# Retiming the peer phase: low-half split between Pool and Vector, the iota and key loads, and the wait before the gated output projection

A Trainium2 kernel in raw Bass, reviewed for correctness before it was run.

## The reference

~~~python
import jax, jax.numpy as jnp
from jax import lax
import numpy as np
D_MODEL = 1024
BATCH = 1
SEQ = 256
DEPTH = 2
CHUNK = 64
N_MIXERS = 2
POOL_WINDOWS = (2, 4, 8, 16)
POOL_GROUPS = len(POOL_WINDOWS)
POOL_GW = D_MODEL // POOL_GROUPS
N_HEADS = 16
HEAD_DIM = D_MODEL // N_HEADS
LEFT_CHUNKS = 8
BAND_CHUNKS = LEFT_CHUNKS + 1
BAND = BAND_CHUNKS * CHUNK
REL_CLIP = 256
D_FF = 2816
CONV_W = 3
N_A = (DEPTH + 1) // 2
N_B = DEPTH // 2
EPS = 1e-6
def rmsnorm(x, g):
    xf = x.astype(jnp.float32)
    y = xf * lax.rsqrt(jnp.mean(xf * xf, axis=-1, keepdims=True) + EPS)
    return (y * g.astype(jnp.float32)).astype(x.dtype)
def pool_mixer(h, w_pool, b_pool, scale):
    B, S, D = h.shape
    hf = h.astype(jnp.float32)
    csp = jnp.concatenate([jnp.zeros((B, 1, D), jnp.float32), jnp.cumsum(hf, axis=1)], axis=1)
    t = jnp.arange(S)
    outs = []
    for g, w in enumerate(POOL_WINDOWS):
        c = csp[:, :, g * POOL_GW:(g + 1) * POOL_GW]
        upper = c[:, 1:]
        lower = jnp.concatenate([jnp.zeros((B, w - 1, POOL_GW), jnp.float32), c[:, :S - w + 1]], axis=1)
        cnt = jnp.minimum(t + 1, w).astype(jnp.float32)[None, :, None]
        outs.append((upper - lower) / cnt)
    pooled = jnp.concatenate(outs, axis=-1)
    y = (pooled - hf).astype(h.dtype).reshape(B, S, POOL_GROUPS, POOL_GW)
    y = jnp.einsum('bsgc,gcd->bsgd', y, w_pool).reshape(B, S, D) + b_pool
    return y * scale
def head_rmsnorm(x, g):
    xf = x.astype(jnp.float32)
    y = xf * lax.rsqrt(jnp.mean(xf * xf, axis=-1, keepdims=True) + EPS)
    return (y * g.astype(jnp.float32)).astype(x.dtype)
def chunk_attention(h, w_qkv, q_norm, k_norm, rel_table, w_o):
    B, S, D = h.shape
    nc = S // CHUNK
    qkv = h @ w_qkv
    q, k, v = jnp.split(qkv, 3, axis=-1)
    q = head_rmsnorm(q.reshape(B, S, N_HEADS, HEAD_DIM), q_norm)
    k = head_rmsnorm(k.reshape(B, S, N_HEADS, HEAD_DIM), k_norm)
    v = v.reshape(B, S, N_HEADS, HEAD_DIM)
    q = q.reshape(B, nc, CHUNK, N_HEADS, HEAD_DIM)
    pad = jnp.zeros((B, LEFT_CHUNKS, CHUNK, N_HEADS, HEAD_DIM), k.dtype)
    kp = jnp.concatenate([pad, k.reshape(B, nc, CHUNK, N_HEADS, HEAD_DIM)], axis=1)
    vp = jnp.concatenate([pad, v.reshape(B, nc, CHUNK, N_HEADS, HEAD_DIM)], axis=1)
    rel = jnp.arange(CHUNK)[:, None] - jnp.arange(BAND)[None, :] + LEFT_CHUNKS * CHUNK
    idx = jnp.clip(rel, -REL_CLIP, REL_CLIP) + REL_CLIP
    bias = rel_table.astype(jnp.float32)[:, idx]
    band_chunk = jnp.repeat(jnp.arange(BAND_CHUNKS), CHUNK)
    scale = HEAD_DIM ** -0.5
    def one_chunk(c):
        qc = lax.dynamic_index_in_dim(q, c, axis=1, keepdims=False)
        kb = lax.dynamic_slice_in_dim(kp, c, BAND_CHUNKS, axis=1).reshape(B, BAND, N_HEADS, HEAD_DIM)
        vb = lax.dynamic_slice_in_dim(vp, c, BAND_CHUNKS, axis=1).reshape(B, BAND, N_HEADS, HEAD_DIM)
        s = jnp.einsum('bqhd,bkhd->bhqk', qc, kb).astype(jnp.float32) * scale + bias[None]
        valid = (band_chunk + c - LEFT_CHUNKS) >= 0
        s = jnp.where(valid[None, None, None, :], s, -1e30)
        p = jax.nn.softmax(s, axis=-1).astype(vb.dtype)
        return jnp.einsum('bhqk,bkhd->bqhd', p, vb)
    o = lax.map(one_chunk, jnp.arange(nc))
    o = jnp.transpose(o, (1, 0, 2, 3, 4)).reshape(B, S, D)
    return o @ w_o
def conv_ffn(h, w_gate, w_val, conv_w, conv_b, w_out):
    S = h.shape[1]
    a = h @ w_gate
    ap = jnp.pad(a, ((0, 0), (CONV_W - 1, 0), (0, 0)))
    a = ap[:, 0:S] * conv_w[0] + ap[:, 1:S + 1] * conv_w[1] + ap[:, 2:S + 2] * conv_w[2] + conv_b
    return (jax.nn.silu(a) * (h @ w_val)) @ w_out
def first_inputs(seed: int = 0) -> dict:
    key = jax.random.key(seed)
    ks = jax.random.split(key, 16)
    f32 = jnp.float32
    D, F = D_MODEL, D_FF
    nrm = lambda k, shape, s: jax.random.normal(k, shape, f32) * s
    return {
        "x": nrm(ks[0], (BATCH, SEQ, D), 1.0),
        "mix_norm": 1.0 + nrm(ks[1], (DEPTH, D), 0.02),
        "ffn_norm": 1.0 + nrm(ks[2], (DEPTH, D), 0.02),
        "pool_w": nrm(ks[3], (N_A, POOL_GROUPS, POOL_GW, POOL_GW), POOL_GW ** -0.5),
        "pool_b": nrm(ks[4], (N_A, D), 0.02),
        "pool_scale": 1.0 + nrm(ks[5], (N_A, D), 0.1),
        "attn_wqkv": nrm(ks[6], (N_B, D, 3 * D), D ** -0.5),
        "attn_q_norm": 1.0 + nrm(ks[7], (N_B, HEAD_DIM), 0.02),
        "attn_k_norm": 1.0 + nrm(ks[8], (N_B, HEAD_DIM), 0.02),
        "attn_rel_bias": nrm(ks[9], (N_B, N_HEADS, 2 * REL_CLIP + 1), 0.1),
        "attn_wo": nrm(ks[10], (N_B, D, D), D ** -0.5),
        "ffn_w_gate": nrm(ks[11], (DEPTH, D, F), D ** -0.5),
        "ffn_w_val": nrm(ks[12], (DEPTH, D, F), D ** -0.5),
        "ffn_conv_w": nrm(ks[13], (DEPTH, CONV_W, F), CONV_W ** -0.5),
        "ffn_conv_b": nrm(ks[14], (DEPTH, F), 0.02),
        "ffn_w_out": nrm(ks[15], (DEPTH, F, D), F ** -0.5),
    }
def first_block(x, mix_norm, ffn_norm, pool_w, pool_b, pool_scale, attn_wqkv, attn_q_norm,
              attn_k_norm, attn_rel_bias, attn_wo, ffn_w_gate, ffn_w_val, ffn_conv_w,
              ffn_conv_b, ffn_w_out):
    for i in range(DEPTH):
        h = rmsnorm(x, mix_norm[i])
        j = i // N_MIXERS
        if i % N_MIXERS == 0:
            x = x + pool_mixer(h, pool_w[j], pool_b[j], pool_scale[j])
        else:
            x = x + chunk_attention(h, attn_wqkv[j], attn_q_norm[j], attn_k_norm[j],
                                    attn_rel_bias[j], attn_wo[j])
        h = rmsnorm(x, ffn_norm[i])
        x = x + conv_ffn(h, ffn_w_gate[i], ffn_w_val[i], ffn_conv_w[i], ffn_conv_b[i], ffn_w_out[i])
    return x
DEPTH_2 = 1
RET_HEADS = 8
RET_DK = 64
RET_DV = 128
RET_CHUNK = 128
ROPE_BASE = 10000.0
SB_HEADS = 8
SB_DH = 64
SB_BLOCK = 128
PEER_HEADS = 8
N_KEYS = 128
N_EXPERTS = N_KEYS * N_KEYS
PEER_TOPK = 16
PEER_DKEY = 256
PEER_CHUNK = 128
RET_QK = RET_HEADS * RET_DK
RET_V = RET_HEADS * RET_DV
SB_W = SB_HEADS * SB_DH
IN_SIZES = (RET_QK, RET_QK, RET_V, RET_V, SB_W, SB_W, SB_W, D_MODEL, D_MODEL)
IN_WIDTH = sum(IN_SIZES)
def rmsnorm_2(x, g):
    xf = x.astype(jnp.float32)
    y = xf * lax.rsqrt(jnp.mean(xf * xf, axis=-1, keepdims=True) + EPS)
    return (y * g.astype(jnp.float32)).astype(x.dtype)
def group_norm(y, g):
    yf = y.astype(jnp.float32)
    mu = jnp.mean(yf, axis=-1, keepdims=True)
    var = jnp.mean(jnp.square(yf - mu), axis=-1, keepdims=True)
    return (yf - mu) * lax.rsqrt(var + EPS) * g.astype(jnp.float32)
def rope(x, pos):
    half = x.shape[-1] // 2
    freqs = ROPE_BASE ** (-jnp.arange(half, dtype=jnp.float32) / half)
    ang = pos[:, None] * freqs[None, :]
    cos = jnp.cos(ang)[:, None, :]
    sin = jnp.sin(ang)[:, None, :]
    xf = x.astype(jnp.float32)
    x1, x2 = xf[..., :half], xf[..., half:]
    return jnp.concatenate([x1 * cos - x2 * sin, x1 * sin + x2 * cos], axis=-1)
def retention(q, k, v):
    B, S, H, dk = q.shape
    dv = v.shape[-1]
    C = RET_CHUNK
    n = S // C
    log_g = jnp.log1p(-jnp.exp2(-5.0 - jnp.arange(H, dtype=jnp.float32)))
    i = jnp.arange(C, dtype=jnp.float32)
    diff = i[:, None] - i[None, :]
    dmask = jnp.where(diff >= 0, jnp.exp(log_g[:, None, None] * jnp.maximum(diff, 0.0)), 0.0)
    q_dec = jnp.exp(log_g[:, None] * (i + 1.0)).T[None, :, :, None]
    k_dec = jnp.exp(log_g[:, None] * (C - 1.0 - i)).T[None, :, :, None]
    c_dec = jnp.exp(log_g * C)[None, :, None, None]
    def chunks(t):
        return jnp.moveaxis(t.reshape(B, n, C, H, t.shape[-1]), 1, 0)
    def step(state, xs):
        qc, kc, vc = xs
        scores = jnp.einsum('bihd,bjhd->bhij', qc, kc) * dmask[None]
        y = jnp.einsum('bhij,bjhe->bihe', scores, vc)
        y = y + jnp.einsum('bihd,bhde->bihe', qc, state) * q_dec
        state = state * c_dec + jnp.einsum('bjhd,bjhe->bhde', kc * k_dec, vc)
        return state, y
    state0 = jnp.zeros((B, H, dk, dv), jnp.float32)
    _, ys = lax.scan(step, state0, (chunks(q), chunks(k), chunks(v)))
    return jnp.moveaxis(ys, 0, 1).reshape(B, S, H, dv)
def stick_breaking(q, k, v):
    B, S, H, d = q.shape
    n = S // SB_BLOCK
    scale = SB_DH ** -0.5
    qh = jnp.transpose(q, (0, 2, 1, 3))
    kh = jnp.transpose(k, (0, 2, 1, 3))
    vh = jnp.transpose(v, (0, 2, 1, 3))
    qb = jnp.moveaxis(qh.reshape(B, H, n, SB_BLOCK, d), 2, 0)
    kpos = jnp.arange(S)
    def block(args):
        qi, bi = args
        z = jnp.einsum('bhtd,bhsd->bhts', qi, kh).astype(jnp.float32) * scale
        tpos = bi * SB_BLOCK + jnp.arange(SB_BLOCK)
        mask = kpos[None, :] < tpos[:, None]
        log_stay = jnp.where(mask, jax.nn.log_sigmoid(-z), 0.0)
        later = lax.cumsum(log_stay, axis=3, reverse=True) - log_stay
        w = jnp.where(mask, jnp.exp(jax.nn.log_sigmoid(z) + later), 0.0)
        return jnp.einsum('bhts,bhsd->bhtd', w.astype(vh.dtype), vh)
    out = lax.map(block, (qb, jnp.arange(n)))
    out = jnp.moveaxis(out, 0, 2).reshape(B, H, S, d)
    return jnp.transpose(out, (0, 2, 1, 3)).reshape(B, S, H * d)
def peer(x, w_q, sub_keys_1, sub_keys_2, u_tab, v_tab):
    B, S, D = x.shape
    T = PEER_CHUNK
    n = S // T
    xc = jnp.moveaxis(x.reshape(B, n, T, D), 1, 0)
    k1 = sub_keys_1.astype(jnp.float32)
    k2 = sub_keys_2.astype(jnp.float32)
    def block(xb):
        q = (xb @ w_q).reshape(B, T, PEER_HEADS, 2, PEER_DKEY // 2).astype(jnp.float32)
        s1 = jnp.einsum('bthd,nd->bthn', q[..., 0, :], k1)
        s2 = jnp.einsum('bthd,nd->bthn', q[..., 1, :], k2)
        v1, i1 = lax.top_k(s1, PEER_TOPK)
        v2, i2 = lax.top_k(s2, PEER_TOPK)
        cand_s = (v1[..., :, None] + v2[..., None, :]).reshape(B, T, PEER_HEADS, PEER_TOPK * PEER_TOPK)
        cand_i = (i1[..., :, None] * N_KEYS + i2[..., None, :]).reshape(B, T, PEER_HEADS, PEER_TOPK * PEER_TOPK)
        top_s, pos = lax.top_k(cand_s, PEER_TOPK)
        idx = jnp.take_along_axis(cand_i, pos, axis=-1)
        g = jax.nn.softmax(top_s, axis=-1)
        u_sel = jnp.take(u_tab, idx, axis=0)
        h = jnp.einsum('bthkd,btd->bthk', u_sel, xb)
        a = (jax.nn.gelu(h.astype(jnp.float32)) * g).astype(xb.dtype)
        return jnp.einsum('bthk,bthkd->btd', a, jnp.take(v_tab, idx, axis=0))
    y = lax.map(block, xc)
    return jnp.moveaxis(y, 0, 1).reshape(B, S, D)
def second_inputs(seed: int = 0) -> dict:
    key = jax.random.key(seed)
    ks = jax.random.split(key, 17)
    f = jnp.float32
    nrm = lambda k, shape, s: jax.random.normal(k, shape, f) * s
    gain = lambda k, shape: 1.0 + 0.02 * jax.random.normal(k, shape, f)
    return {
        'x': jax.random.normal(ks[0], (BATCH, SEQ, D_MODEL), f),
        'norm_attn': gain(ks[1], (DEPTH_2, D_MODEL)),
        'w_in': nrm(ks[2], (DEPTH_2, D_MODEL, IN_WIDTH), D_MODEL ** -0.5),
        'ret_q_norm': gain(ks[3], (DEPTH_2, RET_DK)),
        'ret_k_norm': gain(ks[4], (DEPTH_2, RET_DK)),
        'ret_group_norm': gain(ks[5], (DEPTH_2, RET_V)),
        'sb_q_norm': gain(ks[6], (DEPTH_2, SB_DH)),
        'sb_k_norm': gain(ks[7], (DEPTH_2, SB_DH)),
        'w_branch_ret': nrm(ks[8], (DEPTH_2, RET_V, D_MODEL), RET_V ** -0.5),
        'w_branch_sb': nrm(ks[9], (DEPTH_2, SB_W, D_MODEL), SB_W ** -0.5),
        'w_out': nrm(ks[10], (DEPTH_2, D_MODEL, D_MODEL), D_MODEL ** -0.5),
        'norm_ffn': gain(ks[11], (DEPTH_2, D_MODEL)),
        'peer_w_q': nrm(ks[12], (DEPTH_2, D_MODEL, PEER_HEADS * PEER_DKEY), D_MODEL ** -0.5),
        'peer_sub_keys_1': nrm(ks[13], (DEPTH_2, N_KEYS, PEER_DKEY // 2), (PEER_DKEY // 2) ** -0.5),
        'peer_sub_keys_2': nrm(ks[14], (DEPTH_2, N_KEYS, PEER_DKEY // 2), (PEER_DKEY // 2) ** -0.5),
        'peer_u': nrm(ks[15], (DEPTH_2, N_EXPERTS, D_MODEL), D_MODEL ** -0.5),
        'peer_v': nrm(ks[16], (DEPTH_2, N_EXPERTS, D_MODEL), PEER_HEADS ** -0.5),
    }
def second_block(x, norm_attn, w_in, ret_q_norm, ret_k_norm, ret_group_norm, sb_q_norm, sb_k_norm,
              w_branch_ret, w_branch_sb, w_out, norm_ffn, peer_w_q, peer_sub_keys_1,
              peer_sub_keys_2, peer_u, peer_v):
    B, S, D = x.shape
    pos = jnp.arange(S, dtype=jnp.float32)
    split_points = np.cumsum(IN_SIZES)[:-1].tolist()
    for l in range(DEPTH_2):
        xn = rmsnorm_2(x, norm_attn[l])
        proj = xn @ w_in[l]
        rq, rk, rv, rg, sq, sk, sv, ga, gb = jnp.split(proj, split_points, axis=-1)
        rq = rope(rmsnorm_2(rq.reshape(B, S, RET_HEADS, RET_DK), ret_q_norm[l]), pos)
        rk = rope(rmsnorm_2(rk.reshape(B, S, RET_HEADS, RET_DK), ret_k_norm[l]), pos) * (RET_DK ** -0.5)
        ret = retention(rq, rk, rv.reshape(B, S, RET_HEADS, RET_DV).astype(jnp.float32))
        ret = group_norm(ret, ret_group_norm[l].reshape(RET_HEADS, RET_DV)).reshape(B, S, RET_V)
        ret = ret.astype(x.dtype) * jax.nn.silu(rg)
        y_a = ret @ w_branch_ret[l]
        sq = rmsnorm_2(sq.reshape(B, S, SB_HEADS, SB_DH), sb_q_norm[l])
        sk = rmsnorm_2(sk.reshape(B, S, SB_HEADS, SB_DH), sb_k_norm[l])
        sb = stick_breaking(sq, sk, sv.reshape(B, S, SB_HEADS, SB_DH))
        y_b = sb @ w_branch_sb[l]
        mixed = jax.nn.sigmoid(ga) * y_a + jax.nn.sigmoid(gb) * y_b
        x = x + mixed @ w_out[l]
        hn = rmsnorm_2(x, norm_ffn[l])
        x = x + peer(hn, peer_w_q[l], peer_sub_keys_1[l], peer_sub_keys_2[l], peer_u[l], peer_v[l])
    return x
def setup_inputs(seed=0):
    out = dict(first_inputs(seed))
    for name, value in second_inputs(seed + 1).items():
        if name != "x":
            out[name + "_2"] = value
    return out
def reference(
    x, mix_norm, ffn_norm, pool_w, pool_b, pool_scale, attn_wqkv, attn_q_norm, attn_k_norm,
    attn_rel_bias, attn_wo, ffn_w_gate, ffn_w_val, ffn_conv_w, ffn_conv_b, ffn_w_out,
    norm_attn_2, w_in_2, ret_q_norm_2, ret_k_norm_2, ret_group_norm_2, sb_q_norm_2, sb_k_norm_2,
    w_branch_ret_2, w_branch_sb_2, w_out_2, norm_ffn_2, peer_w_q_2, peer_sub_keys_1_2,
    peer_sub_keys_2_2, peer_u_2, peer_v_2,
):
    x = first_block(
        x, mix_norm, ffn_norm, pool_w, pool_b, pool_scale, attn_wqkv, attn_q_norm, attn_k_norm,
        attn_rel_bias, attn_wo, ffn_w_gate, ffn_w_val, ffn_conv_w, ffn_conv_b, ffn_w_out,
    )
    return second_block(
        x, norm_attn_2, w_in_2, ret_q_norm_2, ret_k_norm_2, ret_group_norm_2, sb_q_norm_2,
        sb_k_norm_2, w_branch_ret_2, w_branch_sb_2, w_out_2, norm_ffn_2, peer_w_q_2,
        peer_sub_keys_1_2, peer_sub_keys_2_2, peer_u_2, peer_v_2,
    )
_drawn_inputs = setup_inputs
def setup_inputs(seed=0):
    import zlib
    import numpy as np
    out = dict(_drawn_inputs(seed))
    spreads = {}
    factors = {'attn_q_norm': 8.0,
     'attn_k_norm': 8.0,
     'attn_rel_bias': 3.495,
     'ffn_conv_b': 3.16,
     'norm_attn_2': 3.824,
     'ret_q_norm_2': 7.126,
     'ret_k_norm_2': 7.228,
     'ret_group_norm_2': 20.917,
     'sb_q_norm_2': 32.76,
     'sb_k_norm_2': 30.467,
     'norm_ffn_2': 28.128}
    for name, (base, spread) in spreads.items():
        noise = np.random.default_rng([zlib.crc32(name.encode()), seed]).standard_normal(out[name].shape)
        drawn = base * np.exp(spread * noise) if base else spread * noise
        out[name] = __import__('jax').numpy.asarray(drawn.astype(out[name].dtype))
    for name, factor in factors.items():
        out[name] = (out[name] * factor).astype(out[name].dtype)
    return out
~~~

## The kernel before

This version deadlocked:

~~~text
DeadlockException: Deadlock detected!
simulate(): machine quiescent with 30 timeline(s) still parked — deadlock:
  core 0 I-10919: parked on SemWait { wait: SyncWait { sync_type: semaphore, id: 159, ant_name: Some("s_gl"), wait_mode: sem_ge_imm, wait_value: Some(45), wait_reg: None }, receive_overhead_ns: 12 }
  core 0 I-1367: parked on SemWait { wait: SyncWait { sync_type: semaphore, id: 134, ant_name: Some("s_ms"), wait_mode: sem_ge_imm, wait_value: Some(6), wait_reg: None }, receive_overhead_ns: 35 }
  core 0 I-1369: parked on DeviceAcquire { device: Engine { engine: Pool, component: WAIT_STAGE }, role: OTHER, parts: DeviceParts { mask: 65535, mode: 0 } }
  core 0 I-1371: parked on DeviceAcquire { device: Engine { engine: Pool, component: WAIT_STAGE }, role: OTHER, parts: DeviceParts { mask: 65535, mode: 0 } }
  core 0 I-1373: parked on DeviceAcquire { device: Engine { engine: Pool, component: WAIT_STAGE }, role: OTHER, parts: DeviceParts { mask: 65535, mode: 0 } }
  core 0 I-1375: parked on DeviceAcquire { device: Engine { engine: Pool, component: WAIT_STAGE }, role: OTHER, parts: DeviceParts { mask: 65535, mode: 0 } }
  core 0 I-1377: parked on DeviceAcquire { device: Engine { engine: Pool, component: WAIT_STAGE }, role: OTHER, parts: DeviceParts { mask: 65535, mode: 0 } }
  core 0 I-1379: parked on DeviceAcquire { device: Engine { engine: Pool, component: WAIT_STAGE }, role: OTHER, parts: DeviceParts { mask: 65535, mode: 0 } }
[cut]
~~~

Parts that the change does not touch are left out, as marked.

~~~python
import math
from contextlib import ExitStack
import numpy as np
import concourse.bass as bass
from concourse import mybir
F = mybir.dt.float32
R = mybir.dt.float32r
U32 = mybir.dt.uint32
B16 = mybir.dt.bfloat16
ALU = mybir.AluOpType
ACT = mybir.ActivationFunctionType
AX = mybir.AxisListType.X
T = 256
D = 1024
KD = D // 128
FF = 2816
JF = FF // 128
EPS = 1e-6
NRAW = 4
NSPLIT = 3
BLK = 1024
NEG = -3.4028234663852886e38
_PARAMS = [("mix_norm0", 8), ("mix_norm1", 8), ("ffn_norm0", 8), ("ffn_norm1", 8), ("pool_b", 8),
           ("pool_scale", 8), ("attn_q_norm", 1), ("attn_k_norm", 1), ("conv0", 66), ("conv1", 66),
           ("conv_b0", 22), ("conv_b1", 22), ("norm_attn_2", 8), ("ret_q_norm", 1), ("ret_k_norm", 1),
           ("group_norm", 8), ("sb_q_norm", 1), ("sb_k_norm", 1), ("norm_ffn_2", 8)]
PCOL = {}
NPAR = 0
for _n, _w in _PARAMS:
    PCOL[_n] = NPAR
    NPAR += _w
CCOL = {}
NCON = 0
for _n, _w in [("ident", 128), ("one", 1), ("blk2", 2), ("sel2", 512), ("rot", 128), ("tri", 128), ("ones", 128),
               ("cen", 128), ("sel1", 512), ("decay", 3072), ("nmask", 384), ("cos", 256), ("sin", 256),
               ("invcnt", 64), ("iota", 128)]:
    CCOL[_n] = (NCON, _w)
    NCON += _w
NCOMMON = 129
def _order():
    names = [("pool", 0), ("pool", 1)]
    def ffn(l):
        names.extend([(f"gate{l}", 0), (f"val{l}", 0), (f"gate{l}", 1)])
        for j in range(1, JF):
            names.append((f"val{l}", j))
            if j < JF - 1:
                names.append((f"gate{l}", j + 1))
            names.append((f"out{l}", j - 1))
        names.append((f"out{l}", JF - 1))
    ffn(0)
    for m in range(8):
        names.extend([("qk", m), ("qk", 8 + m)])
    names.extend([("v", k) for k in range(8)] + [("wo", k) for k in range(8)])
    ffn(1)
    for m in range(4):
        names.extend([("sqk", m), ("sqk", 4 + m)])
    names.extend(("sv", k) for k in range(4))
    for m in range(4):
        names.extend([("rqk", m), ("rqk", 4 + m)])
    for name in ("rv", "rg", "ga", "gb"):
        names.extend((name, k) for k in range(8))
    names.extend(("sbbr", k) for k in range(4))
    names.append(("rbr", 0))
    for m in range(1, 8):
        names.extend([("rbr", m), ("wout", m - 1)])
    names.append(("wout", 7))
    names.extend(("pq", k) for k in range(16))
    names.extend(("u", k) for k in range(128))
    names.extend(("w", k) for k in range(128))
    return names
ORDER = _order()
N_BLOCKS = len(ORDER)
AT = {name: b for b, name in enumerate(ORDER)}
ENTRY = [0, AT["gate0", 0], AT["qk", 0], AT["gate1", 0], AT["sqk", 0], AT["pq", 0]]
GAIN = ["mix_norm0", "ffn_norm0", "mix_norm1", "ffn_norm1", "norm_attn_2", "norm_ffn_2"]
ATT, MIX, PQ, UP, WP = AT["qk", 0], AT["sqk", 0], AT["pq", 0], AT["u", 0], AT["w", 0]
FIRST_BATCH = 31
NBATCH = T // 8
def low_on_pool(b):
    if ATT + 5 <= b < ENTRY[3]:
        return b % 3 == 0
    if PQ + 5 <= b < UP + FIRST_BATCH:
        return True
    return UP + FIRST_BATCH <= b < WP and b % 2 == 0
LOW = []
_made = [0, 0]
for _b in range(N_BLOCKS):
    _made[low_on_pool(_b)] += 1
    LOW.append((low_on_pool(_b), _made[low_on_pool(_b)]))
ATT_BANK = [4 + n % 3 for n in range(16)]
SQK_BANK = [4, 5, 6, 4, 5, 6, 4, 5]
RQK_BANK = [5, 6, 4, 5, 6, 4, 5, 6]
SCO_BANK = [(2, 3), (0, 1)] * 4
PTR_BANK = [(2, 3), (0, 1)] * 3 + [(2, 3), (5, 6)]
PV_BANK = [0, 1, 0, 1, 4, 7, 5, 6]
Z_BANK = [(2, 3), (0, 1)] * 2
ZV_BANK = [0, 1, 2, 3]
PV_SLOT = {22: 0, 23: 2, 25: 4, 26: 6}
GATED_SLOT = {38: 0, 39: 1, 44: 2, 49: 3}
RBR_SLOT = {57: 0, 58: 1, 60: 2, 62: 3, 64: 4, 66: 5, 68: 6, 70: 7}
EXP_SLOT = {15: 0, 28: 1}
def tokens_before(c):
    n = 0
    for q in range(NBATCH):
        for k in range(2):
            if FIRST_BATCH + 3 * q + 2 + k <= c:
                n = 8 * q + 4 * k + 4
    return n
def tmg_of(c):
    return sum(tokens_before(k) > 0 for k in range(c))
def meets_before(c):
    return tokens_before(c) // 4
def head_fin(h, i):
    return 4 * h + i + 1 if h < 8 else 32 + 2 * (h - 8) + i + 1
def head_sel(h, i):
    return 2 * h + i + 1 if h < 8 else 16 + (h - 8) + 1
def c128(i):
    return slice(128 * i, 128 * i + 128)
def head_rows(a):
    return slice(64 * a, 64 * a + 64)
SPANS = ((0, 128), (128, 384))
TURN_SLOT = {18: 0, 31: 1}
def build(nc, wall, par, con, xt, rel, keys, out):
    ctx = ExitStack()
    with ctx:
        def sb(name, shape, dt=F, where=None):
            return (where or ctx).enter_context(nc.sbuf_tensor(name, shape, dt))
        def sem(name):
            return ctx.enter_context(nc.semaphore(name))
        XT = sb("XT", [128, KD, T])
        HH, HL = sb("HH", [128, KD, T], R), sb("HL", [128, KD, T], R)
        GH, GL = sb("GH", [128, 2, T], R), sb("GL", [128, 2, T], R)
        RAW = sb("RAW", [128, NRAW, BLK])
        WH, WL = sb("WH", [128, NSPLIT, BLK], R), sb("WL", [128, NSPLIT, BLK], R)
        PAR, COM = sb("PAR", [128, NPAR]), sb("COM", [128, NCOMMON])
        NHALF, ONEC = sb("NHALF", [128, 2, 8]), sb("ONEC", [128, 1])
        RN = sb("RN", [128, T])
        SM = [sb(f"SM{i}", [128, 2]) for i in range(3)]
        bank = [ctx.enter_context(nc.psum_tensor(f"ps{i}", [128, 512], F)) for i in range(8)]
        IDENT, ONE = COM[:, 0:128], COM[:, 128:129]
        def par_col(name, j=0):
            c = PCOL[name] + j
            return PAR[:, c:c + 1]
        def acc(m):
            return bank[m // 2][:, (m % 2) * T:(m % 2) * T + T]
        def con_at(name, rows=128):
            o, n = CCOL[name]
            return con[0:rows, o:o + n]
        early = ExitStack()
        SQN = sb("SQN", [128, KD, T], F, early)
        PAD = T + 16
        with ExitStack() as ph:
            INV = sb("INV", [128, 64], F, ph)
            H0 = sb("H0", [128, KD, PAD], F, ph)
            PA, PB = sb("PA", [128, KD, PAD], F, ph), sb("PB", [128, KD, PAD], F, ph)
            Y = sb("Y", [128, KD, T], F, ph)
            BS = sb("BS", [128, 8], F, ph)
        with ExitStack() as ph:
            FG, FC, FS, FP = (sb(n, [128, 2, T], F, ph) for n in ("FG", "FC", "FS", "FP"))
        with ExitStack() as ph:
            B = sb("B", [128, 16, 384], F, ph)
            BLK2, SEL2 = sb("BLK2", [128, 2], F, ph), sb("SEL2", [8, 512], F, ph)
            Q, K = sb("Q", [128, KD, T], F, ph), sb("K", [128, KD, T], F, ph)
            VN = sb("VN", [128, 2, D], F, ph)
            SS, PT = sb("SS", [128, 16, 384], F, ph), sb("PT", [128, 16, 384], F, ph)
            SQG = sb("SQG", [128, 4, T], F, ph)
            AH, AL = sb("AH", [128, KD, T], R, ph), sb("AL", [128, KD, T], R, ph)
            MX, NM, SE, RC = (sb(n, [128, 32], F, ph) for n in ("MX", "NM", "SE", "RC"))
            HS = [[sb(f"HS{k}{i}", [128, 2, 8], F, ph) for i in range(3)] for k in range(2)]
            HT = [sb(f"HT{k}", [8, T], F, ph) for k in range(2)]
        with ExitStack() as ph:
            BLK2M, SEL2M = sb("BLK2M", [128, 2], F, ph), sb("SEL2M", [8, 512], F, ph)
            NMASK = sb("NMASK", [128, 384], F, ph)
            TRI, ONES, ROT, CEN = (sb(n, [128, 128], F, ph) for n in ("TRI", "ONES", "ROT", "CEN"))
            CS, SN = sb("CS", [128, T], F, ph), sb("SN", [128, T], F, ph)
            SEL1 = sb("SEL1", [8, 512], F, ph)
            DEC = sb("DEC", [128, 8, 384], F, ph)
            RQ, RK, SQ, SK = (sb(n, [128, 4, T], F, ph) for n in ("RQ", "RK", "SQ", "SK"))
            RV, SV = sb("RV", [128, 2, D], F, ph), sb("SV", [128, 2, 512], F, ph)
            RG, GA, GB = (sb(n, [128, KD, T], F, ph) for n in ("RG", "GA", "GB"))
            SBH, SBL = sb("SBH", [128, 4, T], R, ph), sb("SBL", [128, 4, T], R, ph)
            RTH, RTL = sb("RTH", [128, KD, T], R, ph), sb("RTL", [128, KD, T], R, ph)
            ZS, LS, NS = (sb(n, [128, 2, 768], F, ph) for n in ("ZS", "LS", "NS"))
            SQM = sb("SQM", [128, 4, T], F, ph)
            RP = sb("RP", [128, 2, T], F, ph)
            MS = [[sb(f"MS{k}{i}", [128, 2, 8], F, ph) for i in range(3)] for k in range(2)]
            MT = [sb(f"MT{k}", [8, T], F, ph) for k in range(2)]
        early.close()
        with ExitStack() as ph:
            IOTA = sb("IOTA", [128, 128], F, ph)[:, :]
            BIG = sb("BIG", [128, 128 * T], F, ph)
            RB = sb("RB", [128, 5, T], B16, ph)
            IREP = sb("IREP", [128, 128, 8], B16, ph)
            GT_ = sb("GT_", [128, 2, T], F, ph)
            OX = sb("OX", [128, 1024], B16, ph)
        BIG3 = BIG[:, :].rearrange("p (c t) -> p c t", t=T)
        XB = XT[:, :, :].rearrange("p k t -> p (k t)").bitcast(B16)
# ... lines 198 to 204 left out
        KEY, QT = scratch(2, 128), scratch(16, T)
        SC = [scratch(16, 128), scratch(16, 128)]
        I1F, I2F, GT = (scratch(8, 16) for _ in range(3))
        S2 = scratch(1, 256)[:, 0, :]
        TV = [scratch(16, 16), scratch(16, 16)]
        TI = [scratch(16, 16).bitcast(U32), scratch(16, 16).bitcast(U32)]
        CV = scratch(8, 16)
        CI, AB = scratch(8, 16).bitcast(U32), scratch(8, 16).bitcast(U32)
        AF, IF = scratch(8, 16), scratch(16, 16)
        CAND, OH = scratch(1, 2048)[:, 0, :], scratch(1, 2048)[:, 0, :]
        SMX = scratch(1, 8)[:, 0, :]
        SC4 = CAND.rearrange("p (h a b) -> p h a b", h=8, a=16)
        OH4 = OH.rearrange("p (h a b) -> p h a b", h=8, a=16)
        assert top // T > FIRST_BATCH
        d_x = [sem(f"d_x{i}") for i in range(4)]
        d_raw = [sem(f"d_raw{i}") for i in range(NRAW)]
        d_rel = [sem(f"d_rel{i}") for i in range(4)]
        d_dec = [sem(f"d_dec{i}") for i in range(4)]
        d_par, d_con, d_inv, d_sel, d_mid, d_iota, d_key, d_out = (sem(n) for n in (
            "d_par", "d_con", "d_inv", "d_sel", "d_mid", "d_iota", "d_key", "d_out"))
        s_blk, s_hi, s_lo, s_lop = (sem(n) for n in ("s_blk", "s_hi", "s_lo", "s_lop"))
        s_x, s_hh, s_hl, s_sq, s_sum, s_n1, s_ms, s_pw, s_iv, s_bc, s_rn, s_acc = (sem(n) for n in (
            "s_x", "s_hh", "s_hl", "s_sq", "s_sum", "s_n1", "s_ms", "s_pw", "s_iv", "s_bc", "s_rn", "s_acc"))
        s_const, s_zero, s_h0, s_wp, s_wv, s_yt, s_ph, s_pl, s_bs, s_pm, s_py = (sem(n) for n in (
            "s_const", "s_zero", "s_h0", "s_wp", "s_wv", "s_yt", "s_ph", "s_pl", "s_bs", "s_pm", "s_py"))
        s_v0, s_a1, s_v1, s_cv, s_silu, s_srn, s_v3, s_gh, s_gl = (sem(n) for n in (
            "s_v0", "s_a1", "s_v1", "s_cv", "s_silu", "s_srn", "s_v3", "s_gh", "s_gl"))
        s_ev, s_evn, s_evsq, s_hsum, s_hms, s_hpow, s_hinv, s_htr, s_hrt, s_hsel, s_hfin = (sem(n) for n in (
            "s_ev", "s_evn", "s_evsq", "s_hsum", "s_hms", "s_hpow", "s_hinv", "s_htr", "s_hrt", "s_hsel", "s_hfin"))
        s_mb, s_sco, s_bia, s_max, s_neg, s_exp, s_rec, s_prob, s_ptr, s_pt, s_pv, s_ah, s_al = (sem(n) for n in (
            "s_mb", "s_sco", "s_bia", "s_max", "s_neg", "s_exp", "s_rec", "s_prob", "s_ptr", "s_pt", "s_pv", "s_ah", "s_al"))
        s_z, s_zc, s_zl, s_zn, s_zm, s_zs, s_zt, s_za, s_ze, s_zw, s_zv, s_sbh, s_sbl = (sem(n) for n in (
            "s_z", "s_zc", "s_zl", "s_zn", "s_zm", "s_zs", "s_zt", "s_za", "s_ze", "s_zw", "s_zv", "s_sbh", "s_sbl"))
        s_rot, s_rs, s_rc, s_rr, s_u1, s_ud, s_u2, s_uy, s_u3, s_uc, s_uq, s_ug, s_rth, s_rtl = (sem(n) for n in (
            "s_rot", "s_rs", "s_rc", "s_rr", "s_u1", "s_ud", "s_u2", "s_uy", "s_u3", "s_uc", "s_uq", "s_ug", "s_rth", "s_rtl"))
        s_rgs, s_gas, s_gbs, s_sbm, s_rp = (sem(n) for n in ("s_rgs", "s_gas", "s_gbs", "s_sbm", "s_rp"))
        s_xin, s_xn, s_qt, s_scm, s_sc, s_route, s_gt, s_rtr = (sem(n) for n in (
            "s_xin", "s_xn", "s_qt", "s_scm", "s_sc", "s_route", "s_gt", "s_rtr"))
        s_oh, s_pd, s_pp, s_bt, s_mm, s_mc, s_gel, s_tmg, s_xo = (sem(n) for n in (
            "s_oh", "s_pd", "s_pp", "s_bt", "s_mm", "s_mc", "s_gel", "s_tmg", "s_xo"))
        def wait_low(eng, b):
            pool_made, n = LOW[b]
            eng.wait_ge(s_lop if pool_made else s_lo, n)
        def low(eng, b):
            eng.wait_ge(s_hi, b + 1)
            wh, wl = WH[:, b % NSPLIT, :], WL[:, b % NSPLIT, :]
            ins = eng.tensor_tensor(wl, RAW[:, b % NRAW, :], wh.bitcast(F), ALU.subtract)
            ins.then_inc(s_lop if LOW[b][0] else s_lo, 1)
        def sync_program(sp):
            for k in range(4):
                two = slice(2 * k, 2 * k + 2)
                sp.dma_start(XT[:, two, :], xt[:, two, :]).then_inc(d_x[k], 16)
            sp.dma_start(PAR[:, :], par).then_inc(d_par, 16)
            sp.dma_start(COM[:, :], con[:, 0:NCOMMON]).then_inc(d_con, 16)
            sp.dma_start(INV[:, :], con_at("invcnt")).then_inc(d_inv, 16)
            for b in range(N_BLOCKS):
                if b >= NRAW:
                    wait_low(sp, b - NRAW)
                sp.dma_start(RAW[:, b % NRAW, :], wall[b]).then_inc(d_raw[b % NRAW], 16)
                if b == ATT + 5:
                    sp.wait_ge(s_x, 16)
                    sp.dma_start(BLK2[:, :], con_at("blk2")).then_inc(d_sel, 16)
                    sp.dma_start(SEL2[:, :], con_at("sel2", 8)).then_inc(d_sel, 16)
                if ATT + 7 <= b < ATT + 23 and (b - ATT - 7) % 4 == 0:
                    g = (b - ATT - 7) // 4
                    sp.dma_start(B[:, 4 * g:4 * g + 4, :], rel[:, 4 * g:4 * g + 4, :]).then_inc(d_rel[g], 16)
                if b == MIX + 5:
                    sp.wait_ge(s_x, 32)
                    sp.dma_start(BLK2M[:, :], con_at("blk2")).then_inc(d_sel, 16)
                    sp.dma_start(SEL2M[:, :], con_at("sel2", 8)).then_inc(d_sel, 16)
                    for name, t in (("nmask", NMASK), ("tri", TRI), ("ones", ONES), ("rot", ROT), ("cos", CS),
                                    ("sin", SN), ("cen", CEN)):
                        sp.dma_start(t[:, :], con_at(name)).then_inc(d_mid, 16)
                    sp.dma_start(SEL1[:, :], con_at("sel1", 8)).then_inc(d_mid, 16)
                if MIX + 14 <= b < MIX + 22 and (b - MIX) % 2 == 0:
                    m = (b - MIX - 14) // 2
                    o = CCOL["decay"][0] + 768 * m
                    sp.dma_start(DEC[:, 2 * m:2 * m + 2, :], con[:, o:o + 768].rearrange("p (h c) -> p h c", h=2)).then_inc(d_dec[m], 16)
                if b == PQ + 5:
                    sp.wait_ge(s_x, 40)
                    sp.dma_start(IOTA, con_at("iota")).then_inc(d_iota, 16)
                    sp.dma_start(KEY, keys).then_inc(d_key, 16)
            for s in range(NRAW):
                sp.wait_ge(d_raw[s], 16 * len(range(s, N_BLOCKS, NRAW)))
            for k in range(4):
                sp.wait_ge(s_xo, 2 * k + 2)
                sp.dma_start(out[:, 2 * k:2 * k + 2, :], XT[:, 2 * k:2 * k + 2, :]).then_inc(d_out, 16)
            sp.wait_ge(d_out, 64)
        def pool_program(pool):
            def power(r):
                pool.wait_ge(s_ms, r + 1)
                pool.tensor_tensor(SM[0][:, :], SM[1][:, :], NHALF[:, 0, 0:2], ALU.pow).then_inc(s_pw, 1)
            def head_power(h, small, w):
                pool.wait_ge(s_hms, h + 1)
                pool.tensor_tensor(small[0][:, :, 0:w], small[1][:, :, 0:w], NHALF[:, :, 0:w], ALU.pow).then_inc(s_hpow, 1)
            def square(n, taken, o, i):
                pool.wait_ge(s_ev, taken)
                pool.tensor_tensor(o, i, i, ALU.mult).then_inc(s_evsq, 1)
            def low_if_mine(b):
                if low_on_pool(b):
                    low(pool, b)
            pool.memset(NHALF[:, :, :], -0.5).then_inc(s_const, 1)
            pool.memset(ONEC[:, :], 1.0).then_inc(s_const, 1)
            pool.memset(H0[:, :, 0:16], 0.0).then_inc(s_zero, 1)
            pool.wait_ge(s_const, 1)
            power(0)
            pool.wait_ge(d_par, 16)
            at_b, at_s = PCOL["pool_b"], PCOL["pool_scale"]
            pool.tensor_tensor(BS[:, :], PAR[:, at_b:at_b + 8], PAR[:, at_s:at_s + 8], ALU.mult).then_inc(s_bs, 1)
            pool.wait_ge(s_zero, 1)
            pool.wait_ge(s_h0, 2)
            src = H0[:, 6:8, :]
            for step in range(4):
                sh, at = 1 << step, (2 << step) - 1
                dst = (PA, PB)[step % 2][:, 6:8, :]
                if step:
                    pool.wait_ge(s_wp, step)
                pool.tensor_tensor(dst[:, :, at:PAD], src[:, :, at:PAD], src[:, :, at - sh:PAD - sh], ALU.add).then_inc(s_wp, 1)
                src = dst
            power(1)
            def ffn(l):
                for j in range(JF):
                    q = JF * l + j
                    pool.wait_ge(s_silu, q + 1)
                    pool.tensor_tensor(FS[:, j % 2, :], FS[:, j % 2, :], RN[:, :], ALU.mult).then_inc(s_srn, 1)
            ffn(0)
            power(2)
            for n in range(3, 32):
                for c in (0, 1, 2) if n == 3 else (n - 1,):
                    if c < 16:
                        if c >= 4:
                            pool.wait_ge(s_hsum, c // 4)
                        square(c, c + 1, SQG[:, c % 4, :], (Q, K)[c % 2][:, c // 2, :])
                low_if_mine(ATT + n + 2)
                if 4 <= n <= 16 and n % 4 == 0:
                    g = n // 4 - 1
                    head_power(g, HS[g % 2], 8)
            power(3)
            ffn(1)
            power(4)
            def retention_square(m):
                s = m % 2
                pool.wait_ge(s_uc, m + 1)
                pool.tensor_tensor(NS[:, s, 0:512], LS[:, s, 0:512], LS[:, s, 0:512], ALU.mult).then_inc(s_uq, 1)
            for n in range(3, 50):
                for c in (0, 1, 2) if n == 3 else (n - 1,):
                    if c < 8:
                        if c >= 4:
                            pool.wait_ge(s_hsum, 4 + c // 4)
                        square(c, 16 + c + 1, SQM[:, c % 4, :], (SQ, SK)[c % 2][:, c // 2, :])
                    elif 12 <= c < 20:
                        pool.wait_ge(s_hsum, 3 + c // 4)
                        square(c, 16 + c - 3, SQM[:, c % 4, :], (RQ, RK)[c % 2][:, (c - 12) // 2, :])
                if n in (4, 8, 16, 20):
# ... lines 359 to 366 left out
            def weighted(q):
# ... lines 368 to 370 left out
                pool.tensor_tensor(P3, O2, RB[:, 4, 8 * q:8 * q + 8].unsqueeze(1).to_broadcast([128, 128, 8]),
                                   ALU.mult).then_inc(s_pp, 1)
            for b in range(PQ + 3, WP):
                low_if_mine(b + 2)
                c = b - UP
                if c >= FIRST_BATCH and (c - FIRST_BATCH) % 3 == 0 and (c - FIRST_BATCH) // 3 < NBATCH:
                    weighted((c - FIRST_BATCH) // 3)
        def scalar_program(act):
            def high(b):
# ... lines 380 to 383 left out
            def enter(r):
                b0 = ENTRY[r]
                for m in range(KD):
                    act.wait_ge(s_x, 8 * r - 8 + m + 1)
                    if r == 1 and m == 0:
                        act.wait_ge(s_blk, 2)
                    act.activation(HH[:, m, :], XT[:, m, :], ACT.Identity, scale=par_col(GAIN[r], m)).then_inc(s_hh, 1)
                act.wait_ge(s_n1, r)
                for m in range(KD):
                    act.activation(SQN[:, m, :], XT[:, m, :], ACT.Square).then_inc(s_sq, 1)
# ... lines 394 to 486 left out
            enter(4)
            def stick_copied(m):
                act.wait_ge(d_mid, 128)
                for a in range(2):
                    act.wait_ge(s_z, 2 * m + a + 1)
                    if m >= 2:
                        act.wait_ge(s_zv, m - 1)
                    act.activation(ZS[:, m % 2, 384 * a:384 * a + 384], bank[Z_BANK[m][a]][:, 0:384], ACT.Copy,
                                   scale=0.125).then_inc(s_zc, 1)
            def stick_softplus(m):
                Z, L = ZS[:, m % 2, :], LS[:, m % 2, :]
                act.wait_ge(s_zc, 2 * m + 2)
                act.activation(L, Z, ACT.Abs).then_inc(s_zl, 1)
                act.wait_ge(s_zl, 3 * m + 1)
                act.activation(L, L, ACT.Exp, scale=-1.0).then_inc(s_zl, 1)
                act.wait_ge(s_zl, 3 * m + 2)
                act.activation(L, L, ACT.Ln, bias=ONEC[:, :]).then_inc(s_zl, 1)
            def stick_exp(m):
                act.wait_ge(s_za, 2 * m + 2)
                act.activation(LS[:, m % 2, :], ZS[:, m % 2, :], ACT.Exp).then_inc(s_ze, 1)
            def stick_high(m):
                act.wait_ge(s_zv, m + 1)
                act.activation(SBH[:, m, :], bank[ZV_BANK[m]][:, 0:T], ACT.Copy).then_inc(s_sbh, 1)
            def retention_copied(m):
                act.wait_ge(s_u2, m + 1)
                if m >= 2:
                    act.wait_ge(s_rtl, 2 * m - 2)
                act.activation(LS[:, m % 2, 0:512], bank[2][:, :], ACT.Copy).then_inc(s_uy, 1)
            def retention_centred(m):
                act.wait_ge(s_u3, m + 1)
                act.activation(LS[:, m % 2, 0:512], bank[3][:, :], ACT.Copy).then_inc(s_uc, 1)
            def retention_high(m):
                for a in range(2):
                    h = 2 * m + a
                    act.wait_ge(s_ug, h + 1)
                    act.activation(RTH[:, h, :], LS[:, m % 2, T * a:T * a + T], ACT.Copy).then_inc(s_rth, 1)
            for n in range(3, 72):
                high(MIX + n + 2)
                if n in (8, 9, 14, 15):
                    m = {8: 0, 9: 1, 14: 2, 15: 3}[n]
                    stick_copied(m)
                    stick_softplus(m)
                if n in (11, 12, 17, 18):
                    stick_exp({11: 0, 12: 1, 17: 2, 18: 3}[n])
                if n == 12:
                    natural(SV, 0, (6, 4), MIX + 11)
                if n in (13, 14, 19, 20):
                    stick_high({13: 0, 14: 1, 19: 2, 20: 3}[n])
                if n == 24:
                    natural(RV, 0, (4, 5), MIX + 23)
                if n == 28:
                    natural(RV, 1, (6, 7), MIX + 27)
                if n >= 29 and (n - 29) % 5 == 0 and n <= 44:
                    retention_copied((n - 29) // 5)
                if n >= 30 and (n - 30) % 5 == 0 and n <= 45:
                    retention_centred((n - 30) // 5)
                if n == 36:
                    act.wait_ge(s_ev, 16 + 16 + 8)
                    for k in range(2):
                        act.activation(RG[:, 4 * k:4 * k + 4, :], RG[:, 4 * k:4 * k + 4, :], ACT.Silu).then_inc(s_rgs, 1)
                if n in GATED_SLOT:
                    retention_high(GATED_SLOT[n])
                if n == 44:
                    act.wait_ge(s_ev, 16 + 16 + 16)
                    for k in range(2):
                        act.activation(GA[:, 4 * k:4 * k + 4, :], GA[:, 4 * k:4 * k + 4, :], ACT.Sigmoid).then_inc(s_gas, 1)
                if n == 52:
                    act.wait_ge(s_ev, 16 + 16 + 24)
                    for k in range(2):
                        act.activation(GB[:, 4 * k:4 * k + 4, :], GB[:, 4 * k:4 * k + 4, :], ACT.Sigmoid).then_inc(s_gbs, 1)
                if n in RBR_SLOT:
                    m = RBR_SLOT[n]
                    if m >= 2:
                        act.wait_ge(s_blk, AT["wout", m - 2] + 1)
                    act.wait_ge(s_rp, 2 * m + 2)
                    act.activation(GH[:, m % 2, :], RP[:, m % 2, :], ACT.Copy).then_inc(s_gh, 1)
            enter(5)
            def scores_copied(q4):
                for t_ in range(2):
                    act.wait_ge(s_scm, 2 * q4 + t_ + 1)
                    act.activation(SC[t_][:, 4 * q4:4 * q4 + 4, :],
                                   bank[7 - t_][:, :].rearrange("p (a b) -> p a b", b=128), ACT.Copy).then_inc(s_sc, 1)
            def gates_exp(t_):
                act.wait_ge(s_gt, 3 * t_ + 1)
                act.activation(GT, GT, ACT.Exp).then_inc(s_gt, 1)
            def gelu(c):
                n = tokens_before(c)
                act.wait_ge(s_blk, UP + c + 1)
                src = bank[4 + (c + 1) % 2]
                if n == 0:
                    act.activation(BIG3[:, c, :], src[:, 0:T], ACT.Gelu_apprx_tanh).then_inc(s_gel, 1)
                    return
                if n < T:
                    act.activation(BIG3[:, c, n:T], src[:, n:T], ACT.Gelu_apprx_tanh)
                if tmg_of(c) >= 2:
                    act.wait_ge(s_tmg, tmg_of(c) - 1)
                act.activation(GT_[:, c % 2, 0:n], src[:, 0:n], ACT.Gelu_apprx_tanh).then_inc(s_gel, 1)
            def met(i, n):
                act.wait_ge(s_mm, i + 1)
                src = bank[7 - i % 2][:, :].rearrange("p (t c) -> p c t", t=4)
                act.activation(BIG3[:, n:128, 4 * i:4 * i + 4], src[:, n:128, :], ACT.Copy).then_inc(s_mc, 1)
            for l in range(3, 16):
                high(PQ + l + 2)
                if l in (4, 8, 12):
                    scores_copied(l // 4 - 1)
            act.wait_ge(s_blk, PQ + 16)
            for m in range(KD):
                act.wait_ge(s_xn, m + 1)
                act.activation(HH[:, m, :], XT[:, m, :], ACT.Copy).then_inc(s_hh, 1)
            high(UP + 2)
            scores_copied(3)
            for c in range(128):
                if c:
                    gelu(c - 1)
                    for i in range(meets_before(c - 1), meets_before(c)):
                        met(i, c)
                    high(UP + c + 2)
                if c in EXP_SLOT:
                    gates_exp(EXP_SLOT[c])
            gelu(127)
            for c in range(128):
                if c == 0:
                    act.wait_ge(s_tmg, tmg_of(127) + 1)
                if c >= 2:
                    act.wait_ge(s_blk, WP + c - 1)
                act.activation(GH[:, c % 2, :], BIG3[:, c, :], ACT.Copy).then_inc(s_gh, 1)
                if WP + c + 2 < N_BLOCKS:
                    high(WP + c + 2)
        def tensor_program(pe):
            def mm(o, l, r, start, stop):
                return pe.matmul(o, l, r, start=start, stop=stop, skip_group_check=True)
            def mm3(o, lh, ll, rh, rl, start, stop):
                mm(o, lh, rh, start, False)
                mm(o, lh, rl, False, False)
                return mm(o, ll, rh, False, stop)
            def project(b, o, hi, lo, nk=KD, base=0, per_k=None, half=None):
                wh, wl = WH[:, b % NSPLIT, :], WL[:, b % NSPLIT, :]
                for k in range(nk):
                    if per_k is not None:
                        pe.wait_ge(s_hl, per_k + k + 1)
                    c = slice(base + 128 * k, base + 128 * k + 128)
                    ins = mm3(o, wh[:, c], wl[:, c], hi[:, k, :], lo[:, k, :], k == 0, k == nk - 1)
                    if k == 3 and half is not None:
                        half()
                return ins
            def block(b, o, hi=HH, lo=HL, per_k=None, half=None):
                wait_low(pe, b)
                project(b, o, hi, lo, KD, 0, per_k, half).then_inc(s_blk, 1)
            def accumulate(b, hi, lo, first=False, last=False, free=None):
# ... lines 636 to 653 left out
            def norm_sum(r, o):
                pe.wait_ge(s_sum, 7 * r + 7)
                mm(o[:, 0:1], SQN[:, 0, c128(0)], ONE, True, True)
                mm(o[:, 1:2], SQN[:, 0, c128(1)], ONE, True, True).then_inc(s_n1, 1)
            def norm_spread(r, o):
                pe.wait_ge(s_iv, 4 * r + 4)
# ... lines 660 to 995 left out
            for l in range(3, 16):
# ... lines 997 to 999 left out
                pe.wait_ge(s_qt, l - 2 if l == 3 else 2 if l == 4 else l - 1)
                block(PQ + l, bank[4 + (l + 1) % 2][:, 0:T], half=half)
            key_scores(3)
            for c in range(128):
                if c < 2:
                    pe.wait_ge(s_qt, 15 + c)
                else:
                    pe.wait_ge(s_gel, c - 1)
                block(UP + c, bank[4 + (c + 1) % 2][:, 0:T], per_k=40 if c == 0 else None)
                if c in TURN_SLOT:
                    route_turn(TURN_SLOT[c])
                if c >= FIRST_BATCH + 1 and c - FIRST_BATCH - 1 < 3 * NBATCH:
                    q, step = divmod(c - FIRST_BATCH - 1, 3)
                    if step < 2:
                        gate_matmuls(q, step)
            for c in range(128):
                pe.wait_ge(s_gl, 2 * JF + 8 + c + 1)
                accumulate(WP + c, GH[:, c % 2, :], GL[:, c % 2, :], False, c == 127)
        def vector_program(dve):
            def tt(o, a, b, op):
# ... lines 1020 to 1031 left out
            def norm_mean(r, o):
                dve.wait_ge(s_n1, r + 1)
                dve.tensor_scalar(SM[1][:, :], o[:, 0:2], 1.0 / D, EPS, ALU.mult, ALU.add).then_inc(s_ms, 1)
            def norm_root(r):
# ... lines 1036 to 1044 left out
            def enter(r):
# ... lines 1046 to 1050 left out
                for m in range(KD):
                    if r >= 2:
                        if m == 6:
                            dve.wait_ge(s_blk, b0)
                        elif m % 2 == 0:
                            dve.wait_ge(s_acc, 3 * (r - 2) + m // 2 + 1)
                        tt(XT[:, m, :], XT[:, m, :], acc(m), ALU.add).then_inc(s_x, 1)
                    if m:
                        x_low(m - 1)
# ... lines 1060 to 1118 left out
            for m in range(KD):
                dve.wait_ge(s_py, m + 1)
                tt(XT[:, m, :], XT[:, m, :], Y[:, m, :], ALU.add).then_inc(s_x, 1)
                if m == 3:
                    low(dve, 3)
# ... lines 1124 to 1248 left out
            def stick_terms(m):
                Z, L, N = ZS[:, m % 2, :], LS[:, m % 2, :], NS[:, m % 2, :]
# ... lines 1251 to 1298 left out
            for n in range(3, 72):
# ... lines 1300 to 1304 left out
                for c in (0, 1, 2) if n == 3 else (n - 1,):
# ... lines 1306 to 1322 left out
                    elif n in RBR_SLOT:
# ... lines 1324 to 1327 left out
                        dve.wait_ge(s_ev, 32 + 32 + m + 1)
                        tt(r, r, GB[:, m, :], ALU.add).then_inc(s_rp, 1)
                low_if_mine(MIX + n + 2)
                if n in RBR_SLOT:
# ... lines 1332 to 1476 left out
            for l in range(3, 17):
                for k in (0, 1, 2) if l == 3 else (l - 1,):
                    dve.wait_ge(s_blk, PQ + k + 1)
                    tt(QT[:, k, :], bank[6 if k == 2 else 4 if k == 0 else 5 if k == 1 else 4 + (k + 1) % 2][:, 0:T],
                       RN[:, :], ALU.mult).then_inc(s_qt, 1)
                low_if_mine(PQ + l + 2)
                if 5 <= l < 16:
                    keys_top(2 * (l - 5))
# ... lines 1485 to 1499 left out
            rows(1)
            for c in range(FIRST_BATCH, 128):
                for i in range(meets_before(c - 1), meets_before(c)):
                    meet(i, c)
                gated(c - 1)
                low_if_mine(UP + c + 2)
                q, step = divmod(c - FIRST_BATCH, 3)
                if step == 0 and q < NBATCH:
                    one_hots(q)
            gated(127)
            for c in range(128):
                dve.wait_ge(s_gh, 2 * JF + 8 + c + 1)
                tt(GL[:, c % 2, :], BIG3[:, c, :], GH[:, c % 2, :].bitcast(F), ALU.subtract).then_inc(s_gl, 1)
                if WP + c + 2 < N_BLOCKS:
                    low_if_mine(WP + c + 2)
            for m in range(KD):
                if m == 6:
# ... lines 1517 to 1613 left out
def kernel(**inputs):
# ... lines 1615 to 1626 left out
    args = [nc.dram_tensor(n, a if n == "wall" else a.shape, F, kind="ExternalInput").ap() for n, a in arrays.items()]
    out = nc.dram_tensor("out", (128, KD, T), F, kind="ExternalOutput").ap()
# ... lines 1629 to 1634 left out
~~~

## The change

The change reassigns and reorders cross-engine hand-offs late in the second block. Pool now makes the low halves of the weight blocks up to and including `UP + FIRST_BATCH + 1`, and the alternating split starts at the first block that the Vector loop reaches. The iota and key tables are loaded one block later, once the last norm's column sums have been read. ScalarE takes each mixed branch tile after one `s_rp` increment per tile.

~~~diff
--- before.py
+++ after.py
@@ -78,11 +78,11 @@
 NBATCH = T // 8
 def low_on_pool(b):
     if ATT + 5 <= b < ENTRY[3]:
         return b % 3 == 0
-    if PQ + 5 <= b < UP + FIRST_BATCH:
+    if PQ + 5 <= b < UP + FIRST_BATCH + 2:
         return True
-    return UP + FIRST_BATCH <= b < WP and b % 2 == 0
+    return UP + FIRST_BATCH + 2 <= b < WP and b % 2 == 0
 LOW = []
 _made = [0, 0]
 for _b in range(N_BLOCKS):
     _made[low_on_pool(_b)] += 1
@@ -279,10 +279,10 @@
                 if MIX + 14 <= b < MIX + 22 and (b - MIX) % 2 == 0:
                     m = (b - MIX - 14) // 2
                     o = CCOL["decay"][0] + 768 * m
                     sp.dma_start(DEC[:, 2 * m:2 * m + 2, :], con[:, o:o + 768].rearrange("p (h c) -> p h c", h=2)).then_inc(d_dec[m], 16)
-                if b == PQ + 5:
-                    sp.wait_ge(s_x, 40)
+                if b == PQ + 6:
+                    sp.wait_ge(s_n1, 6)
                     sp.dma_start(IOTA, con_at("iota")).then_inc(d_iota, 16)
                     sp.dma_start(KEY, keys).then_inc(d_key, 16)
             for s in range(NRAW):
                 sp.wait_ge(d_raw[s], 16 * len(range(s, N_BLOCKS, NRAW)))
@@ -557,9 +557,9 @@
                 if n in RBR_SLOT:
                     m = RBR_SLOT[n]
                     if m >= 2:
                         act.wait_ge(s_blk, AT["wout", m - 2] + 1)
-                    act.wait_ge(s_rp, 2 * m + 2)
+                    act.wait_ge(s_rp, m + 1)
                     act.activation(GH[:, m % 2, :], RP[:, m % 2, :], ACT.Copy).then_inc(s_gh, 1)
             enter(5)
             def scores_copied(q4):
                 for t_ in range(2):
~~~

## The check

The check is the build for the chip, then a run in the instruction-level simulator with its race detector on. The run must end, and the outputs must be finite and agree with the reference within bounds. The ways it can end:

A. it passes
B. a data race: two accesses to the same memory (SBUF, PSUM or DRAM) that nothing orders, a PSUM bank conflict among them
C. a semaphore race: a wait that different increments can meet, or an increment or clear that is not ordered with a wait and can change what the wait sees
D. deadlock or hang: instructions wait on each other for ever, whether the build finds the cycle, the simulator stops, or the run times out
E. NaN or inf turns up in an output or on the way
F. wrong values: finite, but they differ from the reference by more than the check allows
G. a read of memory that was never written or still holds another tile's data, or an access out of bounds
H. the build refuses the kernel: no space, an operand or instruction that the hardware rules do not allow, or a check of the builder such as low-precision accumulation
I. the chip stops the program with an error

## The review, before the run

**`s_rp`, the reported hang.** PE stood at `s_gl >= 45`, which is 2·22 + 1, the first `wout` block. The visible Vector code ends each `RBR_SLOT` trip with `tt(r, r, GB[:, m, :], ALU.add).then_inc(s_rp, 1)`. The wait before it, `s_ev` at 32+32+m+1, shows that the multiply is counted on `s_ev`. So `s_rp` rises once per `m`.

- The old wait `2 * m + 2` asked for 2 at m=0. The second increment comes at n=58, after Vector has presumably made the first low half at n=57, which needs this very GH.
- `m + 1` is reached by the add that finishes RP for that `m`.
- RP slot reuse is two tiles later, after Vector has waited on `s_gh`. GH reuse is held by `AT["wout", m - 2] + 1`.

**Low halves.** Counting `ORDER` gives ATT=68, MIX=166, PQ=238, UP=254, WP=382.

- Vector's post-routing loop starts at c=31, so its first low is UP+33=287. Its earlier loop stops at PQ+18=UP+2.
- Under the old rule block 285 (UP+31) was odd and belonged to Vector, yet no visible call makes it.
- Now 285 and 286 go to Pool, at b=UP+29 and b=UP+30. 287 goes to Vector at c=31 and 288 to Pool.
- From there Pool's range ends with WP+1 and Vector covers every odd block plus WP and WP+1. `LOW` is rebuilt from the same predicate, and both engines go in ascending order, so the counts match.

**Order around the first batch.** Pool blocks in `weighted(0)` at c=31, after low 286. Vector's `one_hots(0)` follows low 287, which needs `high(UP+33)`. That needs block UP+30 only, so there is no cycle. In general Pool at 31+3q has already made its lows through UP+32+3q, which is all PE needs to reach that batch's first gate matmul.

**IOTA and KEY loads.** `early.close()` frees SQN before IOTA is placed, so IOTA very likely lies on the start of SQN.

- `s_x >= 40` came before the squares of entry 5, and was no protection. `s_n1 >= 6` is raised by the second matmul of `norm_sum(5)`, the last reader of `SQN[:, 0]`.
- KEY, near the top of BIG if scratch is carved downwards, lies roughly on RP. RP's last readers precede that semaphore through `s_gh`, `s_gl`, `s_x` and `s_sum`.
- While SP waits, raw blocks through PQ+6 are already issued. `norm_sum(5)` must precede RN and hence the first QT, which PE awaits at l=3. It therefore cannot need raw PQ+7.

**Peer phase, visible parts.**

- Bank reuse in the PQ and UP blocks holds. PE waits `s_qt` 1, 2, then l-1, then 15 and 16, then `s_gel >= c - 1`.
- `tokens_before` becomes 4 at c=33 and 256 at c=127. Gate matmul i runs one PE trip before `met` and `meet` take it.
- `GT_` reuse waits on `s_tmg` at c-34, which is `gated(c-2)`; no cycle.
- Scratch adds up to 14984 floats, so top//T would be 69. The first `met` into that region follows `s_mm`, which comes after routing.
- The final loop's `s_gh`/`s_gl` offset of 52 matches 44+8. `s_tmg` is awaited at 95, the count of `gated(33..127)`.

**Least trusted.** The peer phase has not been reached in the run shown, and much of it is cut.

- `met` waits only on `s_mm`. If nothing, directly or through PE, orders the next `meet` on that bank after `met`, ScalarE and VectorE can read one PSUM bank together, which the Trainium skill's PSUM page counts as a collision even for two reads.
- `accumulate(WP + c, ..., False, ...)` relies on a seeded accumulator. Two `acc` halves share a bank, so a second start flag in the seed would clear the first half's written-bits.
- XN must be produced on Vector before the key rows that need `scores_copied(3)`.

None of these is contradicted by visible code, and none can be closed by it. The three edited places are consistent in count and order.

Chances: A 52%, B 14%, C 2%, D 14%, E 3%, F 9%, G 3%, H 2%, I 1%.

Forecast: A

## The result

The version passed the check. It also gave the right result on a Trainium2 chip.

## Why

**The gated copy.** The earlier run stopped with `s_gl` awaited at 45. The offset in `pe.wait_ge(s_gl, 2 * JF + 8 + c + 1)` shows 44 increments from the two FFNs and 8 from the mixing phase, so 45 is the first `wout` tile.

In code order at n=57:
- Vector finishes RP for m=0 with `tt(r, r, GB[:, m, :], ALU.add).then_inc(s_rp, 1)`, giving 1. Its next visible add to `s_rp` is in trip n=58.
- ScalarE, before it copies RP into GH, waited for `2 * m + 2`, which is 2 at m=0.
- The low half GL subtracts that GH. If Vector makes it in the cut `if n in RBR_SLOT:` lines of trip n=57, Vector stands there and never reaches n=58. PE then never gets its 45.

The printed part of the tool text does not show the `s_rp` waiter. Position supports the reading all the same. The first `wout` is block 224, the SP edit acts at block 243 or later, and the Pool edit moves block 285. Only the `s_rp` edit lies where the earlier run stopped. With `act.wait_ge(s_rp, m + 1)` each copy needs exactly the add for its own tile. A wait for `m` would let ScalarE read RP before that add (not run).

**GH reuse.** `act.wait_ge(s_blk, AT["wout", m - 2] + 1)` holds a GH slot until the product that read it is done.

**Ownership of low halves.** The edit moves one block. 286 was even and already Pool's; 285 (UP+31) was odd and Vector's. Vector's visible loop over the `UP` blocks begins at c=31, and its first `low_if_mine(UP + c + 2)` is for 287. Now every block from PQ+5 through 286 is Pool's, made by `for b in range(PQ + 3, WP)`, and 287 is Vector's first. `LOW` is computed from the same predicate, so waits and makers agree.

If no cut line made 285 before, the count meant for 285 was left to the next Vector low half, 287. PE, at `block(UP + c)` for c=31, would then have stood in front of `route_turn(1)`, for which Vector's `rows(1)` waits before it makes 287, so the program would have deadlocked (not run). A count does not name the block that raised it.

**The order at the first batch.** Pool reaches `weighted(0)` at b=UP+31, after low 286. Vector reaches `one_hots(0)` after low 287. That needs `high(UP + c + 2)` at c=31, which follows `gelu(30)` and so block UP+30. Nothing there waits on the batch itself.

**IOTA and KEY.** `early.close()` frees SQN before IOTA is allocated, so IOTA probably lies on the first 128 floats of SQN. The squares of entry 5 come after `s_x` reaches 40, because ScalarE makes all eight HH tiles first. With that placement the old wait would have let the load meet those squares (not run). `sp.wait_ge(s_n1, 6)` is met by the second matmul of `norm_sum(5)`, after both reads of `SQN[:, 0]`. SP has already issued the raw block of PQ+6 when it waits. QT needs RN from the same norm, and PE awaits the first QT at l=3, so the norm cannot depend on raw PQ+7.

**Peer phase.** The pass shows that the gate batches, `met`, `meet` and the final accumulation are ordered and correct in this run. Which cut lines order `met` against `meet` cannot be told from the text.

**Not settled.** No run has one edit without the others. The earlier run stopped before the peer phase, so it does not show that the Pool and SP edits were needed. Addresses are inferred from allocation order.

## On a chip

The version also gave the right result on a Trainium2 chip, so the simulator pass is backed by a run on hardware. It does not show behaviour after other kernels: the Trainium skill's PSUM page says written-bits persist from the previous kernel, so the start flags behind `accumulate` matter, and the lines that seed them are cut. How many chip runs were made is not shown.

## The review in hindsight

The forecast was right. The deciding step was "`s_rp` rises once per `m`". The review drew it from the visible add and from the `s_ev` wait just before it, and then placed the second increment at n=58, behind a low half that needs the copy itself.

Closing the other two edits also mattered. It tied `s_n1 >= 6` to the last reader of `SQN[:, 0]`, and it checked that Vector's first low half is 287 under the new predicate.

The sentence "Now 285 and 286 go to Pool" is loose. 286 is even and was Pool's under the old rule too, so the edit moves only 285.

The review also missed an argument that would have raised its confidence in the cause. The SP and Pool edits act on blocks 243 and 285, well past block 224 where the earlier run stopped. Only the `s_rp` edit could release that wait.

The doubts about `met` against `meet` and about the seeded accumulator fell on cut lines and were rightly left open. The pass answers them for this run.

## What to carry to other kernels

When a wait formula in a loop is edited, count the increments per trip and find the trip that supplies the last one needed; if that trip lies behind the waiter, the program stops, which is the likeliest reading of the earlier run. When work is split between engines by a predicate, check that each engine's loop really visits the blocks the predicate gives it, and that the waits are computed from the same predicate. When several edits follow one deadlock, place each against the point where the run stopped: an edit that comes after the stop in every engine's own stream, engines that run ahead included, cannot have released it.
